# A change to a kernel

A Trainium2 kernel in Tile. Each change is traced through the code before it is run; then its result is given, and at the end why.

## The inputs

From the reference program:

~~~python
D_MODEL = 1024
BATCH = 1
SEQ = 512
DEPTH = 1
EPS = 1e-6
A_HEAD_DIM = 64
A_HEADS_PER_GROUP = 4
A_GROUPS = ((128, 1), (512, 4), (2048, 16))
A_HEADS = A_HEADS_PER_GROUP * len(A_GROUPS)
A_WIDTH = A_HEADS * A_HEAD_DIM
A_OUT = A_HEADS_PER_GROUP * A_HEAD_DIM
A_ROT_DIM = A_HEAD_DIM // 4
A_ROPE_THETA = 500000.0
B_HEADS = 8
B_NOPE = 64
B_ROPE = 32
B_QK = B_NOPE + B_ROPE
B_V = 64
B_Q_RANK = 512
B_KV_RANK = 256
B_ROPE_THETA = 10000.0
B_BLOCK = 128
B_OUT = B_HEADS * B_V
D_FF = 4 * D_MODEL
IN_A = 3 * A_WIDTH
IN_B = B_Q_RANK + B_KV_RANK + B_ROPE
IN_G = 2 * D_MODEL
IN_TOTAL = IN_A + IN_B + IN_G
CHUNK = 64
Q_BLOCK = 128
NEG_BIG = -1e30
EXP_CLIP = 60.0
D_MIX = D_MODEL
N_MIXERS = 4
GROUP_W = D_MIX // N_MIXERS
S5_CH = 16
S5_GROUPS = GROUP_W // S5_CH
S5_STATE = 64
S5_DT_MIN = 1e-3
S5_DT_MAX = 1e-1
HG_HEADS = 4
HG_DH = GROUP_W // HG_HEADS
FOX_HEADS = 4
FOX_DH = GROUP_W // FOX_HEADS
ML_HEADS = 4
ML_DH = GROUP_W // ML_HEADS
ML_CONV = 4
F32 = jnp.float32
def setup_inputs(seed=0):
    out = dict(first_inputs(seed))
    for name, value in second_inputs(seed + 1).items():
        if name != "x":
            out[name + "_2"] = value
    return out
def setup_inputs(seed=0):
    import zlib
    import numpy as np
    out = dict(_drawn_inputs(seed))
    spreads = {}
    factors = {'b_gate': 7.981,
     's5_lambda_re_2': 64.0,
     's5_c_re_2': 2.726,
     'mix_gain_2': 5.301,
     'ln_mix_pre_2': 3.481,
     'ln_mix_post_2': 4.694,
     'ln_ffn_pre_2': 4.369,
     'ln_ffn_post_2': 22.994,
     's5_b_re_2': 2.791,
     's5_b_im_2': 2.947,
     's5_c_im_2': 5.696}
    for name, (base, spread) in spreads.items():
        noise = np.random.default_rng([zlib.crc32(name.encode()), seed]).standard_normal(out[name].shape)
        drawn = base * np.exp(spread * noise) if base else spread * noise
        out[name] = jnp.asarray(drawn.astype(out[name].dtype))
    for name, factor in factors.items():
        out[name] = (out[name] * factor).astype(out[name].dtype)
    return out
~~~

## The kernel

This version passes the check below. Parts that the changes do not touch are left out, as marked.

~~~python
import math
from contextlib import ExitStack, contextmanager
import numpy as np
import concourse.bass as bass
import concourse.tile as tile
from concourse import mybir
from concourse._compat import with_exitstack
F32 = mybir.dt.float32
F32R = mybir.dt.float32r
BF16 = mybir.dt.bfloat16
U32 = mybir.dt.uint32
I32 = mybir.dt.int32
# ... lines 13 to 24 left out
def _units():
# ... lines 26 to 29 left out
    for g in range(3):
        for nm in ("q", "k", "v"):
# ... lines 32 to 34 left out
            for h, (k0, n) in enumerate(TMK[len(c)]):
                u[f"A{nm}{g}", h] = ("w_in", rows(k0, n), c)
# ... lines 37 to 101 left out
    c, s = np.cos(ang).astype(f), np.sin(ang).astype(f)
    return np.concatenate([c, c, -s, s], axis=1)
def _consts():
    c = {}
    c["ident"] = np.eye(128, dtype=np.float32)
    c["ones"] = np.ones((128, 128), np.float32)
    t = np.arange(128)
    c["tri"] = (t[:, None] <= t[None, :]).astype(np.float32)
    c["ropeA"] = np.concatenate(
        [_rope(_perm(g)[128 * j:128 * j + 128], 500000.0, 16) for g in range(2) for j in range(4)], 1)
    c["ropeB"] = np.concatenate([_rope(np.arange(128 * j, 128 * j + 128), 10000.0, 32) for j in range(4)], 1)
    c["ropeS"] = np.concatenate([_rope(_shift_tok(b), 10000.0, 32) for b in range(5)], 1)
    q = np.arange(128)[:, None]
    kk = np.arange(256)[None, :]
    k1 = kk[:, 0:128]
    ok = [abs(kk - q) <= 64, abs(kk - 64 - q) <= 64, abs(k1 - q) <= 64, (k1 - q) % 4 == 0, k1 <= q]
    ms = [np.where(o, 0.0, NEG) for o in ok]
    c["mask"] = np.concatenate(ms, 1).astype(np.float32)
    return c
CONSTS = _consts()
COFF = {}
_n = 0
for _k, _v in CONSTS.items():
    COFF[_k] = (_n, _v.shape[1])
    _n += _v.shape[1]
NCST = _n
P2 = {"lre": 8, "lim": 8, "ldt": 8, "bre": 128, "bim": 128, "cre": 128, "cim": 128, "d": 8, "gb": 12,
      "conv": 16, "wglu": 512}
P2OFF = {}
_n = 0
for _k, _c in P2.items():
    P2OFF[_k] = (_n, _c)
    _n += _c
NP2 = _n
def _hmasks():
    s = np.arange(128)[:, None] % 64
    t = np.arange(64)[None, :]
    m = [s == t]
    for L in (1, 2, 4, 8, 16, 32):
        m.append((s // (2 * L) == t // (2 * L)) & ((s // L) % 2 == 0) & ((t // L) % 2 == 1))
    return np.concatenate(m, 1).astype(np.uint32)
def pack(inp):
    inp = {k: np.asarray(v) for k, v in inp.items()}
    inp = {k: (v[0] if k.endswith("_2") else v) for k, v in inp.items()}
    wp = np.empty(WTOTAL, np.float32)
    for k, (w, r, c) in UNITS.items():
        a = inp[w]
        o = UOFF[k]
        n = 128 * len(r) * len(c)
        c0 = c[0]
        cs = slice(c0, c0 + len(c)) if c == list(range(c0, c0 + len(c))) else c
        blk = np.stack([a[i:i + 128][:, cs] for i in r], 1)
        wp[o:o + n] = blk.reshape(-1)
    pv = np.zeros((128, NPV), np.float32)
    for k, (o, n) in PV.items():
        pv[:, o:o + n] = inp[k].reshape(n, 128).T
    xT = np.ascontiguousarray(inp["x"].reshape(T, KD, 128).transpose(2, 1, 0))
    cst = np.concatenate([CONSTS[k] for k in COFF], 1)
    p2 = np.zeros((128, NP2), np.float32)
    def put(k, a):
        o, n = P2OFF[k]
        p2[0:a.shape[0], o:o + n] = a.reshape(a.shape[0], n)
    def gn(a):
        return a.reshape((8, 2) + a.shape[1:]).transpose((1, 2, 0) + tuple(range(3, a.ndim + 1))).reshape(
            (128, 8) + a.shape[2:])
    put("lre", gn(inp["s5_lambda_re_2"]))
    put("lim", gn(inp["s5_lambda_im_2"]))
    put("ldt", gn(np.broadcast_to(inp["s5_log_dt_2"][:, None], (16, 64))))
    put("bre", gn(inp["s5_b_re_2"]))
    put("bim", gn(inp["s5_b_im_2"]))
    put("cre", gn(inp["s5_c_re_2"].transpose(0, 2, 1)))
    put("cim", gn(inp["s5_c_im_2"].transpose(0, 2, 1)))
    put("d", np.ascontiguousarray(inp["s5_d_2"].reshape(8, 32).T))
    put("gb", np.broadcast_to(inp["gate_bias_2"][None, :], (128, 12)))
    put("conv", inp["mlstm_conv_w_2"].reshape(4, 4, 128).transpose(2, 1, 0))
    put("wglu", inp["s5_w_glu_2"].reshape(2, 128, 256).transpose(1, 0, 2))
    return {"xT": xT, "wp": wp, "pv": pv, "cst": np.ascontiguousarray(cst), "p2": p2, "hm": _hmasks()}
@with_exitstack
def program(ctx: ExitStack, tc: tile.TileContext, A, out):
    nc = tc.nc
# ... lines 182 to 188 stand in the diff
    gpool = ctx.enter_context(tc.tile_pool(name="glob", bufs=1))
    psum = ctx.enter_context(tc.tile_pool(name="ps", bufs=1, space=bass.MemoryType.PSUM))
    dram = ctx.enter_context(tc.tile_pool(name="scr", bufs=1, space=bass.MemoryType.DRAM))
    class CTX:
        pass
    @contextmanager
    def phase(name, **bufs):
        with ExitStack() as st:
            CTX.bufs = bufs
            for a, n in (("cp", "c"), ("sp", "s"), ("up", "u")):
                setattr(CTX, a, st.enter_context(tc.tile_pool(name=f"{n}_{name}", bufs=1, reuse_waits="tile")))
            yield
    def u(nm="u", dt=F32, tag="u"):
        if tag in GLOBAL:
            return gpool.tile([128, 512], dt, name=nm, tag=tag, bufs=GLOBAL[tag])
        return CTX.up.tile([128, 512], dt, name=nm, tag=tag, bufs=CTX.bufs[tag])
    def acc():
        return psum.tile([128, 512], F32, name="acc", tag="acc", bufs=4)
    def mps():
        return psum.tile([128, 512], F32, name="mps", tag="mps", bufs=2)
    def ops():
        return psum.tile([128, 512], F32, name="ops", tag="ops", bufs=2)
    def small(n, nm="s", bufs=8, p=128):
        return CTX.sp.tile([p, n], F32, name=nm, tag=f"s{nm}", bufs=bufs)
    pv = cp.tile([128, NPV], F32, name="pv")
    nc.scalar.dma_start(out=pv, in_=A["pv"])
    nr, nm_ = COFF["ropeA"][0], COFF["mask"][0]
    cst = cp.tile([128, nr], F32, name="cstt")
    def cv(k):
        o, n = COFF[k]
        return cst[:, o:o + n]
    ident, ones, tri = (cv(n) for n in ("ident", "ones", "tri"))
    identb = cp.tile([128, 128], BF16, name="identb")
    def pvc(k, i=0, n=1):
        o, _ = PV[k]
        return pv[:, o + i:o + i + n]
    def wload(keys, pieces=1, between=None, eng=DVE):
        tiles = []
        for key in keys:
            _, r, c = UNITS[key]
            n = len(r) * len(c)
            new = lambda nm, dt, bufs: wpool.tile([128, 1024], dt, name=nm, tag=nm, bufs=bufs)[:, 0:n]
            tiles.append((new("wraw", F32, WB[0]), new("whi", F32R, WB[1]), new("wlo", F32R, WB[1]),
                          UOFF[key], n, len(r)))
        for p in range(pieces):
            cut = lambda n: slice(p * n // pieces, (p + 1) * n // pieces)
            for raw, hi, lo, o, n, nk in tiles:
                nc.sync.dma_start(out=raw[:, cut(n)],
                                  in_=A["wp"][o:o + 128 * n].rearrange("(p n) -> p n", p=128)[:, cut(n)])
            if between is not None:
                between(p)
            for raw, hi, lo, o, n, nk in tiles:
                s = cut(n)
                ACT.copy(hi[:, s], raw[:, s])
                eng.tensor_tensor(lo[:, s], raw[:, s], hi.bitcast(F32)[:, s], op=OP.subtract)
        v = lambda t, nk: t.rearrange("p (k n) -> p k n", k=nk)
        return [(v(hi, nk), v(lo, nk)) for raw, hi, lo, o, n, nk in tiles]
    def wunit(*key):
        return wload([key[0] if len(key) == 1 else key])[0]
    def ktiles(units, col=0, n=128):
        return [(hi[:, k, col:col + n], lo[:, k, col:col + n]) for hi, lo in units for k in range(hi.shape[1])]
    def wtile(keys, eng=DVE):
        return ktiles([wload([key], eng=eng)[0] for key in keys])
    def wrows(nm, n, eng=DVE):
        return ktiles([wload([(nm, h)], eng=eng)[0] for h in range(len(TMK[n]))], 0, n)
    def mm3(ps, w, x, first, last):
        PE.matmul(ps, lhsT=w[0], rhs=x[0], start=first, stop=False)
        PE.matmul(ps, lhsT=w[0], rhs=x[1], start=False, stop=False)
        PE.matmul(ps, lhsT=w[1], rhs=x[0], start=False, stop=last)
    def split(src, scale=None, tag="u", nm="sp"):
        hi, lo = u(nm + "h", F32R, tag=tag), u(nm + "l", F32R, tag=tag)
        if scale is None:
            ACT.copy(hi, src)
            DVE.tensor_tensor(lo, src, hi.bitcast(F32), op=OP.subtract)
        else:
            ACT.activation(hi, src, AF.Copy, scale=scale)
            DVE.scalar_tensor_tensor(lo, src, scale, hi.bitcast(F32), op0=OP.mult, op1=OP.subtract)
        return hi, lo
    def last_pe():
        return next(i for i in reversed(nc.cur_bb.bb.instructions) if i.engine == mybir.EngineType.PE)
    ALL = slice(0, T)
    HALF = (slice(0, 256), slice(256, 512))
    def lin(ps, w, xs, ts=ALL, ks=None):
        n = len(xs)
        for k in ks or range(n):
            mm3(ps, w[k], (xs[k][0][:, ts], xs[k][1][:, ts]), k == 0, k == n - 1)
    def lin_fm(xs, keys, eng=DVE):
        ps = acc()
        lin(ps, wtile(keys, eng), xs)
        return ps
    @contextmanager
    def in_order(engine):
        ins = nc.cur_bb.bb.instructions
        mark = ins[-1]
        yield
        start = next(k for k in reversed(range(len(ins))) if ins[k] is mark) + 1
        prev = None
        for i in [i for i in ins[start:] if i.engine == engine]:
            if prev is not None:
                tc.add_manual_dep(i, prev.name, mybir.DependencyInfo(
                    mybir.DependencyClass.NoSync, mybir.DependencyReason.DATA), reason="in order")
            prev = i
    def woven(steps, hooks):
        with in_order(mybir.EngineType.PE):
            for i, st in enumerate(steps):
                st()
                if i + 1 in hooks:
                    hooks[i + 1]()
            for i in sorted(hooks):
                if i > len(steps):
                    hooks[i]()
    def layer(ms, keys, xs, sink, first=0, carry=None, last=0, post=None, nxt=None, ahead=(), late=None):
        n = len(xs)
        head, body, tail = ms[:first], ms[first:len(ms) - last], ms[len(ms) - last:]
# ... lines 303 to 311 stand in the diff
                    for m in ms:
                        if fresh:
                            ws[m] = wtile(keys(m), POOL)
                        ps[m, h] = half(len(ps))
                    for i, (k, m) in enumerate(steps):
                        mm(ps[m, h], ws[m], k, HALF[h])()
                        if i + 1 in hooks:
                            hooks[i + 1]()
                def sinks(ms, h):
                    for m in ms:
# ... lines 322 to 328 stand in the diff
                    run(B, 0, True, by_m(B), {})
                else:
                    run(B[:1], 0, True, by_m(B[:1]), {})
                    before.apply(HALF[1], pre, pre.sums(HALF[0]), WEAVE[1])
                    run(B[1:], 0, True, by_m(B[1:]), {10: lambda: pre.spread(HALF[0])})
                sinks(head if pre.R else B, 0)
                run(B, 1, False, by_k(B), {})
                if not pre.R:
                    sinks(B, 1)
                run(A, 1, True, by_m(A), {3: lambda: each(pre.sums(HALF[1])), 13: lambda: pre.spread(HALF[1])}
                    if pre.R else {})
                sinks(head if pre.R else A, 1)
        if late is not None:
            late()
        for i, m in enumerate(body):
            if i < len(ahead):
                ps, w = ahead[i]
                lin(ps, w, xs, ks=range(n - 2, n))
            else:
                ps = lin_fm(xs, keys(m))
            sink(m, ps, ALL)
        if tail:
            ws = {m: wtile(keys(m)) for m in tail}
            pss = {m: acc() for m in tail}
            for m in tail:
# ... lines 354 to 360 stand in the diff
    class Fill:
        def __init__(self, lag=1):
            self.plan, self.later = [], [None] * lag
        def __call__(self, n=1):
            for _ in range(n):
                f = None
                while self.plan:
                    f = next(self.plan[0], 0)
                    if f != 0:
                        break
                    f = None
                    self.plan.pop(0)
                self.later.append(f)
                f = self.later.pop(0)
                if f is not None:
                    f()
    def lin_tm(ps, xs, pick, w, c0, n):
        K = len(xs)
        for k in range(K):
            wh, wl = w[k]
            xh, xl = pick(xs[k][0]), pick(xs[k][1])
            mm3(ps, (xh, xl), (wh[:, c0:c0 + n], wl[:, c0:c0 + n]), k == 0, k == K - 1)
    class SumSq:
        def __init__(self):
            self.t, self.seen, self.extra = None, set(), {}
        def add(self, src, ts=ALL, eng=None, keep=False):
            if self.t is None:
                self.t = gpool.tile([128, 512], F32, name="ss", tag="ss", bufs=3)
            n = (ts.start, ts.stop)
            if n == (0, T):
                if not self.seen:
                    self.seen = {(h.start, h.stop) for h in HALF}
                    ACT.activation(self.t, src, AF.Square)
                else:
                    for h in HALF:
                        self.add(src[:, h], h, eng)
            elif n not in self.seen:
                self.seen.add(n)
                ACT.activation(self.t[:, ts], src, AF.Square)
            else:
                s = gpool.tile([128, 256], F32, name="sq", tag="sq", bufs=4)
                ACT.activation(s, src, AF.Square)
                if keep:
                    self.extra.setdefault(ts.start, []).append(s)
                else:
                    (eng or DVE).tensor_tensor(self.t[:, ts], self.t[:, ts], s, op=OP.add)
        def sums(self, picks=None, ts=ALL):
            ps = mps()
            if picks is None:
                parts = []
                for h in HALF:
                    if ts.start <= h.start < ts.stop:
                        for t in (0, 128):
                            parts.append([self.t[:, h.start + t:h.start + t + 128]] +
                                         [e[:, t:t + 128] for e in self.extra.get(h.start, ())])
            else:
                parts = [[p(self.t)] for p in picks]
            for i, p in enumerate(parts):
                for n, a in enumerate(p):
                    PE.matmul(ps[0:a.shape[1], i:i + 1], lhsT=a, rhs=ones[:, 0:1], start=(n == 0),
                              stop=(n == len(p) - 1))
            return ps[:, 0:len(parts)]
    def each(steps):
        for _ in steps:
            pass
    def rsq(dst, src, n, pre=None):
        each(rsq_steps(dst, src, n, pre))
    def rsq_steps(dst, src, n, pre=None):
        m, c = dst.shape
        w = cp.tile([128, 64], F32, name="rsq", tag="rsq", bufs=3)
        x, y, t, d = (w[0:m, 16 * i:16 * i + c] for i in range(4))
        if pre is None:
            DVE.tensor_scalar(x, src, 1.0 / n, EPS, op0=OP.mult, op1=OP.add)
        else:
            for i in range(c):
                DVE.tensor_scalar(x[:, i:i + 1], src[:, i:i + 1], pre[1][:, i:i + 1], EPS, op0=OP.mult, op1=OP.add)
        yield
        DVE.tensor_scalar(d.bitcast(I32), x.bitcast(I32), -0.5, 1597463007.0, op0=OP.mult, op1=OP.add)
        DVE.tensor_scalar(y, x, -0.5, None, op0=OP.mult)
        yield
        for last in (False, False, True):
            if c > 4:
                DVE.tensor_tensor(t, d, d, op=OP.mult)
                yield
                DVE.tensor_tensor(t, t, y, op=OP.mult)
            else:
                for i in range(c):
                    e = slice(i, i + 1)
                    DVE.scalar_tensor_tensor(t[:, e], d[:, e], y[:, e], d[:, e], op0=OP.mult, op1=OP.mult)
            if last and pre is not None:
                DVE.tensor_tensor(d, d, pre[0], op=OP.mult)
            yield
            DVE.scalar_tensor_tensor(dst if last else d, t, 1.5, d, op0=OP.add, op1=OP.mult)
            yield
    def spread(r, n=4):
        ps = mps()
        for i in range(n):
            PE.matmul(ps[:, 128 * i:128 * i + 128], lhsT=r[:, i:i + 1].to_broadcast([128, 128]), rhs=ident,
                      start=True, stop=True)
        return ps
    class Post:
        def __init__(self, gk, old, new, pre=None):
            self.gk, self.old, self.new, self.pre, self.ss = gk, old, new, pre, SumSq()
            self.ys = [u("y", tag="h") for _ in range(8)]
        def sink(self, m, ps, ts, part=None):
            y = self.ys[m][:, ts]
            if part is None:
                ACT.copy(y, ps)
            else:
                DVE.tensor_tensor(y, ps, part, op=OP.add)
            self.ss.add(ps if part is None else y, ts, POOL, keep=(m == 7))
        def sums(self, ts):
            j0, n = ts.start // 128, (ts.stop - ts.start) // 128
            self.r = r = cp.tile([128, 4], F32, name="rpost", tag="rpost", bufs=4)[:, 0:n]
            sums = self.ss.sums(ts=ts)
            if self.pre is None:
                yield from rsq_steps(r, sums, D)
            else:
                p = self.pre[:, j0:j0 + n]
                q = cp.tile([128, 4], F32, name="rpost2", tag="rpost2", bufs=2)[:, 0:n]
                DVE.scalar_tensor_tensor(q, p, 1.0 / D, p, op0=OP.mult, op1=OP.mult)
                yield from rsq_steps(r, sums, D, (p, q))
        def spread(self, ts):
            self.R = spread(self.r, 2)[:, 0:256]
        def apply(self, ts, nxt, steps=(), at=0):
            ys = [y[:, ts] for y in self.ys]
            hs = []
            for m in (0, 4):
                h = gpool.tile([128, 4, 256], F32, name="hr", tag="hr", bufs=2)
                nc.sync.dma_start(out=h, in_=self.old[:, m:m + 4, ts])
                hs += [h[:, i] for i in range(4)]
            todo = []
            for m in range(10):
                if m < 8:
                    todo.append(lambda m=m: DVE.tensor_tensor(ys[m], ys[m], self.R, op=OP.mult))
                if 1 <= m < 9:
                    todo.append(lambda m=m: self.add(m - 1, ts, ys[m - 1], hs[m - 1], nxt))
                if m >= 2 and nxt is not None:
                    todo.append(lambda m=m: nxt.low(self.ys[m - 2], m - 2, ts))
            steps = iter(steps)
            with in_order(mybir.EngineType.DVE):
                for i, f in enumerate(todo):
                    f()
                    if i >= at:
                        next(steps, None)
                each(steps)
            if nxt is not None and ts.start:
                for m in range(8):
                    nc.sync.dma_start(out=self.new[:, m, :], in_=self.ys[m])
        def add(self, m, ts, y, h, nxt):
            DVE.scalar_tensor_tensor(y, y, pvc(self.gk, m), h, op0=OP.mult, op1=OP.add)
            if nxt is not None:
                nxt.high(self.ys[m], m, ts)
            else:
                nc.sync.dma_start(out=self.new[:, m, ts], in_=y)
    class Pre:
        def __init__(self, gk):
            self.gk, self.ss = gk, SumSq()
            self.xs = [(u("xh", F32R, tag="xs"), u("xl", F32R, tag="xs")) for _ in range(KD)]
            self.r = cp.tile([128, 4], F32, name=f"r_{gk}")
            self.R = None
        def high(self, h, k, ts):
            ACT.activation(self.xs[k][0][:, ts], h[:, ts], AF.Copy, scale=pvc(self.gk, k))
            self.ss.add(h[:, ts], ts, POOL, keep=(k >= 6))
        def low(self, h, k, ts):
            hi, lo = self.xs[k]
            DVE.scalar_tensor_tensor(lo[:, ts], h[:, ts], pvc(self.gk, k), hi.bitcast(F32)[:, ts],
                                     op0=OP.mult, op1=OP.subtract)
        def rows(self):
            self.R = u("R")
        def sums(self, ts):
            yield from rsq_steps(self.r[:, ts.start // 128:ts.stop // 128], self.ss.sums(ts=ts), D)
        def spread(self, ts):
            ACT.copy(self.R[:, ts], spread(self.r[:, ts.start // 128:ts.stop // 128], 2)[:, 0:256])
    def rope(X, tab, rot, eng):
        m, h = X.shape[0:2]
        half = rot // 2
        t = small(256, "rope", 2)[0:m]
        t1 = t[:, 0:h * rot].rearrange("p (h r) -> p h r", h=h)
        t2 = t[:, h * rot:2 * h * rot].rearrange("p (h r) -> p h r", h=h)
        b = lambda a: a[:, None, :].to_broadcast([m, h, a.shape[1]])
        eng.tensor_tensor(t1, X, b(tab[:, 0:rot]), op=OP.mult)
        eng.tensor_tensor(t2[:, :, 0:half], X[:, :, half:rot], b(tab[:, rot:rot + half]), op=OP.mult)
        eng.tensor_tensor(t2[:, :, half:rot], X[:, :, 0:half], b(tab[:, rot + half:2 * rot]), op=OP.mult)
        eng.tensor_tensor(X, t1, t2, op=OP.add)
    def tokpick(g, j):
        if g == 0:
            return lambda a: a[:, 128 * j:128 * j + 128]
        return lambda a: a[:, j:T:4]
    def mix1(new):
        H = [u("H", tag="h") for _ in range(KD)]
        ropes = CTX.cp.tile([128, nm_ - nr], F32, name="ropes")
        maskb = CTX.cp.tile([128, 768], BF16, name="maskb")
        def rp(k, i, n):
            o = COFF[k][0] - nr + i * n
            return ropes[:, o:o + n]
        xs = []
        ssx = SumSq()
        def inputs(p):
            for k in (2 * p, 2 * p + 1):
                nc.sync.dma_start(out=H[k], in_=A["xT"][:, k, :])
                xs.append(split(H[k], pvc("norm_mix_pre", k), tag="xs", nm="x"))
        NZ = 3
        ws = [ktiles([w]) for w in wload([("Bz", m) for m in range(NZ)], 4, inputs)]
        nc.sync.dma_start(out=cst, in_=A["cst"][:, 0:nr])
        nc.sync.dma_start(out=ropes, in_=A["cst"][:, nr:nm_])
        nc.gpsimd.dma_start(out=maskb, in_=A["cst"][:, nm_:nm_ + 768])
        POOL.tensor_copy(identb, ident)
        zp = [acc() for _ in range(NZ)]
        for k in range(KD):
            for m in range(NZ):
                mm3(zp[m], ws[m][k], xs[k], k == 0, k == KD - 1)
        zs, ssz = [], [SumSq(), SumSq()]
        def zsink(m, ps):
            sc = pvc("mla_q_norm", m) if m < 4 else pvc("mla_kv_norm", m - 4)
            zs.append(split(ps, sc, nm="z", tag="z"))
            ssz[m // 4].add(ps)
        for k in range(KD):
            ssx.add(H[k])
        for m in range(NZ):
            zsink(m, zp[m])
        for m in range(NZ, 6):
            zsink(m, lin_fm(xs, [("Bz", m)]))
        def shpick(b):
            lo, hi = max(128 * b - 64, 0), min(128 * b + 64, T)
            return lambda a: a[:, lo:hi]
        picks = [tokpick(g, j) for g in range(2) for j in range(4)] + [shpick(b) for b in range(5)]
        rps = ssx.sums(picks)
        r_tm = CTX.cp.tile([128, 13], F32, name="r_tm")
        rsq(r_tm[:, 0:8], rps[:, 0:8], D)
        rsq(r_tm[0:64, 8:13:4], rps[0:64, 8:13:4], D)
        rsq(r_tm[:, 9:12], rps[:, 9:12], D)
        RX = u("RX")
        ACT.copy(RX, spread(r_tm))
        zps = mps()
        for c in range(2):
            for j in range(4):
                PE.matmul(zps[:, 4 * c + j:4 * c + j + 1], lhsT=ssz[c].t[:, 128 * j:128 * j + 128],
                          rhs=ones[:, 0:1], start=True, stop=True)
        rho = CTX.cp.tile([128, 8], F32, name="rho")
        r2 = small(4, "r2", 1)
        DVE.tensor_tensor(r2, r_tm[:, 0:4], r_tm[:, 0:4], op=OP.mult)
        for c in range(2):
            q = rho[:, 4 * c:4 * c + 4]
            DVE.tensor_tensor(q, zps[:, 4 * c:4 * c + 4], r2, op=OP.mult)
            rsq(q, q, (512, 256)[c])
            DVE.tensor_tensor(q, q, r_tm[:, 0:4], op=OP.mult)
# ... lines 608 to 610 left out
        for m in range(8):
# ... lines 612 to 621 left out
            POOL.tensor_tensor(ta, ta, tb, op=OP.add)
            mix.append(split(ta, 0.5, tag="g", nm="mx"))
        po = Post("norm_mix_post", A["xT"], new)
        pre = Pre("norm_mlp_pre")
        layer(list(range(8)), lambda m: [("out", m)], mix, po.sink, last=TAIL, post=po, nxt=pre)
        return po, pre
    def mixers1(xs, zs, r_tm, rho, RX, rp, maskb, shpick):
# ... lines 629 to 632 left out
        def proj_v(g):
# ... lines 634 to 636 left out
            for j in range(5 if g == 0 else 4):
# ... lines 638 to 647 left out
                if g == 0:
                    kp = small(32, "kp", 3)
                    ACT.activation(kp[0:m], ps[0:m, 256:288], AF.Copy, scale=r_tm[0:m, rc:rc + 1])
                    rope(kp[0:m, None, :], rp("ropeS", j, 64)[0:m], 32, POOL)
# ... lines 652 to 656 left out
        def proj_qk(g, nm):
            us = wrows(f"A{nm}{g}", 256)
            res = QKV[g][nm] = [u(f"{nm}T", tag="g"), u(f"{nm}T", tag="g")]
            tps = {}
            for j in range(4):
# ... lines 662 to 667 left out
                rope(t.rearrange("p (h d) -> p h d", h=4)[:, :, 0:16], rp("ropeA", 4 * (g > 0) + j, 32), 16, POOL)
# ... lines 669 to 689 left out
        def rows_b():
            DVE.tensor_scalar(rq, rho[:, 0:4], sB, None, op0=OP.mult)
            ACT.copy(RK, spread(rho[:, 4:8]))
# ... lines 693 to 809 left out
        def weights_a():
# ... lines 811 to 830 left out
            for (g, jp), o in OG.items():
                x = 4 * (g > 0) + 2 * jp
                ov = o.rearrange("p (j h d) -> p j h d", j=2, h=4)
                POOL.tensor_tensor(ov, ov, w[:, x:x + 2, g, :, None].to_broadcast([128, 2, 4, 64]), op=OP.mult)
# ... lines 835 to 948 left out
    def groups(sizes, tiles, xs, sink, carry, down, hid, post, nxt, between=()):
        n0 = 0
        lead = 0
        part = add_part(post)
        for g, n in enumerate(sizes):
# ... lines 954 to 961 left out
            layer(list(range(8)), lambda m: [down(m, g)], [hid[m] for m in ms],
                  lambda m, ps, ts: part(g, last, m, ps, ts), last=TAIL if last else 0, post=post, nxt=nxt)
# ... lines 964 to 974 left out
    def ffn1(carry, old, new, between):
# ... lines 976 to 978 left out
        def sink(key, ps, ts):
# ... lines 980 to 986 left out
            POOL.tensor_tensor(a, a, a, op=OP.mult)
            DVE.tensor_tensor(lo, a, hi.bitcast(F32), op=OP.subtract)
        def stats():
            DVE.tensor_scalar(r2, pre.ss.sums(), 1.0 / D, EPS, op0=OP.mult, op1=OP.add)
# ... lines 991 to 997 left out
    def cmul(re, im, ar, ai, br, bi, t, eng=POOL):
# ... lines 999 to 1004 left out
    class S5:
        def scalars(self):
            n5 = P2OFF["gb"][0]
            self.p2 = p2 = CTX.cp.tile([128, n5], F32, name="p2")
            nc.scalar.dma_start(out=p2, in_=A["p2"][:, 0:n5])
# ... lines 1010 to 1074 left out
        def maps(self, hb):
# ... lines 1076 to 1080 left out
            for t in VP + CP + [C0]:
                POOL.memset(t, 0.0)
            def pad(dst, i, src, neg=False):
                d = dst.rearrange("p (b i e q) -> p b i e q", b=4, i=4, e=2)
                for e in range(2):
                    r = slice(64 * e, 64 * e + 64)
                    POOL.tensor_scalar(d[r, :, i, e, :], src[r], -1.0 if neg else 1.0, 0.0, op0=OP.mult, op1=OP.add)
# ... lines 1088 to 1130 left out
            POOL.memset(self.TM[hb], 0.0)
# ... lines 1132 to 1135 left out
        def tables(self):
            f = lambda t: t.rearrange("p (b c) -> p b c", b=4)
            cur = self.ph[1]
            for hb in range(2):
                self.RH[hb] = u("rh", tag="g")
                for c in range(2):
                    self.CT[c][hb] = u("ct", tag="g")
                    POOL.memset(f(self.CT[c][hb])[:, :, 0:1], 1.0 - c)
                DVE.tensor_copy(f(self.RH[hb]), self.rho4[:, 4 * hb:4 * hb + 4, None].to_broadcast([128, 4, 128]))
                POOL.memset(f(self.RH[hb])[:, :, 0:1], 0.0)
# ... lines 1146 to 1157 left out
    def mix2(carry, old, new, s5):
        o2, ow = P2OFF["gb"][0], P2OFF["wglu"][0]
        p2, wglu = CTX.cp.tile([128, ow - o2], F32, name="p2b"), u("wglu")
        nc.gpsimd.dma_start(out=p2, in_=A["p2"][:, o2:ow])
        nc.gpsimd.dma_start(out=wglu, in_=A["p2"][:, ow:ow + 512])
        causal = CTX.cp.tile([128, 128], BF16, name="causal")
        nc.gpsimd.dma_start(out=causal, in_=A["cst"][:, nm_ + 768:nm_ + 896])
        hm = u("hm", U32)[:, 0:448]
        nc.gpsimd.dma_start(out=hm, in_=A["hm"])
        one256 = CTX.cp.tile([128, 256], F32, name="one256")
        POOL.memset(one256, 1.0)
# ... lines 1169 to 1186 left out
        layer(list(range(8)), lambda m: [("out2", m)], Y, po.sink, ahead=ahead, late=lambda: NC.end(1),
              last=TAIL, post=po, nxt=nxt)
        return po, nxt
    def mixers2(xs, rt, rh, RX, first, s5, p2, pc, wglu, causal, hm, one256):
# ... lines 1191 to 1226 left out
        def s5_in(hb):
# ... lines 1228 to 1240 left out
            POOL.tensor_tensor(t[0], t[0], t[1], op=OP.add)
            POOL.tensor_tensor(t[2], t[2], t[3], op=OP.subtract)
# ... lines 1243 to 1249 left out
            for x in X:
                POOL.memset(f4(x)[:, :, 0:1], 0.0)
            POOL.tensor_tensor(f4(X[0])[:, :, 1:128], f4(t[0])[:, :, 0:127], f4(t[2])[:, :, 0:127], op=OP.subtract)
            POOL.tensor_tensor(f4(X[1])[:, :, 1:128], f4(t[1])[:, :, 0:127], f4(t[3])[:, :, 0:127], op=OP.add)
# ... lines 1254 to 1279 left out
        def s5_norm():
            r = small(4, "r5", 1)
            rsq(r, ssa.sums(), 4 * 256)
            return r
        def s5_end(r):
            RA = spread(r)
# ... lines 1286 to 1305 left out
        def decay(m):
# ... lines 1307 to 1314 left out
            POOL.tensor_tensor(w, w, l1, op=OP.subtract)
# ... lines 1316 to 1327 left out
        def coarse(m):
            b64[m] = hscan(m, 64)
            for L in (256, 128, 64):
# ... lines 1331 to 1337 left out
                POOL.tensor_tensor(e4[:, :, 0], b4[:, :, 0], end[:, :, None].to_broadcast([128, n, L]),
# ... lines 1339 to 1358 left out
        def gates_1():
# ... lines 1360 to 1365 left out
            POOL.memset(FC, 0.0)
# ... lines 1367 to 1414 left out
        def mv_sink(j, ps):
            POOL.memset(MV[j][:, :, 64:65], 1.0)
# ... lines 1417 to 1426 left out
        def fox_sink(nm):
            r1, r2, sg, sc = {"fq": (64, 96, 1.0, 0.125), "fk": (96, 64, -1.0, 1.0)}[nm]
            def sink(m, ps):
                for e in range(2):
# ... lines 1431 to 1433 left out
                    POOL.memset(t[64:97], 0.0)
                    DVE.scalar_tensor_tensor(t[0:64], ps[rr], sc, RX[rr], op0=OP.mult, op1=OP.mult)
                    ACT.activation(t[r1:r1 + 1], Frow[32 * h:32 * h + 1], AF.Copy, scale=sg)
                    POOL.memset(t[r2:r2 + 1], 1.0)
# ... lines 1438 to 1520 left out
        def level(L):
            o_ = []
            for m in range(2):
# ... lines 1524 to 1528 left out
                POOL.tensor_tensor(v3(E), v3(b64[m]), ref, op=OP.subtract)
# ... lines 1530 to 1536 left out
        class Headnorm:
# ... lines 1538 to 1555 left out
            def end(self, i):
# ... lines 1557 to 1561 left out
                for a in range(2):
                    g = pvc("mix_gain_2", self.gi + a)
                    hi, lo = (x[:, HALF[i]] for x in self.res[a])
# ... lines 1565 to 1573 left out
        def d_scores(h, ncm, blocks, ST):
            m, e = h // 2, h % 2
            rr = slice(64 * e, 64 * e + 64)
            for i in blocks:
# ... lines 1578 to 1587 left out
                POOL.affine_select(out=E[:, 0:128], in_=E[:, 0:128], pattern=[[1, 128]], compare_op=OP.is_ge,
# ... lines 1589 to 1636 left out
        plan.extend([tm("hi", hi_sink, 268, POOL), tm("mv", mv_sink, 256, POOL), tm("fv", fv_sink, 256, POOL)])
# ... lines 1638 to 1712 left out
        POOL.memset(half, 0.5)
# ... lines 1714 to 1775 left out
    def ffn2(carry, old, new):
# ... lines 1777 to 1798 left out
        po.spread(HALF[1])
        po.apply(HALF[1], None)
# ... lines 1801 to 1823 left out
~~~

## The check

Each version is built for the chip and then run in the instruction-level simulator with its race detector on. The run must end, and the outputs must be finite and agree with the reference within bounds. A version can fail by a data race, a semaphore race, a deadlock, NaN or inf, wrong values, a read of memory that it has not written, or a refusal by the build. The simulator fills memory that was never written with NaN and refuses most reads of bytes that still belong to an earlier tile. Tile gives a tile its slot at its first write; tiles of one tag take their slots in the order in which the code first writes them, while other ready work may be reordered; a deadlock over slots is found when the kernel is built.

## Change 1, to the kernel above

~~~diff
--- before.py
+++ after.py
@@ -182,7 +182,7 @@
     PE, ACT, DVE, POOL = nc.tensor, nc.scalar, nc.vector, nc.gpsimd
     GLOBAL = {"xs": 16, "h": 8, "g": 18}
     WB = (3, 5)
-    WEAVE = (6, 8)
+    WEAVE = (12, 3)
     HEAD, TAIL = 6, 3
     cp = ctx.enter_context(tc.tile_pool(name="cst", bufs=1))
     wpool = ctx.enter_context(tc.tile_pool(name="w", bufs=1))
@@ -303,9 +303,9 @@
         mm = lambda ps, w, k, ts: lambda: mm3(ps, w[k], (xs[k][0][:, ts], xs[k][1][:, ts]), k == 0, k == n - 1)
         if head:
             before, pre = carry
-            A, B = head[:len(head) // 2], head[len(head) // 2:]
+            A, B = head[:4], head[4:]
             half = lambda i: (ops if i in spare else acc)()[:, 0:256]
-            spare = (4, 5, 10, 11)
+            spare = (4, 5, 9, 10)
             with in_order(mybir.EngineType.PE):
                 ps, ws = {}, {}
                 def run(ms, h, fresh, steps, hooks):
@@ -322,7 +322,7 @@
                         sink(m, ps[m, h], HALF[h])
                 by_k = lambda ms: [(k, m) for k in range(n) for m in ms]
                 by_m = lambda ms: [(k, m) for m in ms for k in range(n)]
-                run(A, 0, True, by_k(A), {20: lambda: before.spread(HALF[1])})
+                run(A, 0, True, by_k(A), {22: lambda: before.spread(HALF[1])})
                 if not pre.R:
                     before.apply(HALF[1], pre)
                     sinks(A, 0)
@@ -354,7 +354,7 @@
                 lin(pss[m][:, HALF[0]], ws[m], xs, HALF[0])
                 sink(m, pss[m][:, HALF[0]], HALF[0])
             woven([mm(pss[m][:, HALF[1]], ws[m], k, HALF[1]) for m in tail for k in range(n)],
-                  {3: lambda: each(post.sums(HALF[0])), 13: lambda: post.spread(HALF[0])})
+                  {6: lambda: each(post.sums(HALF[0])), 15: lambda: post.spread(HALF[0])})
             for m in tail:
                 sink(m, pss[m][:, HALF[1]], HALF[1])
             post.apply(HALF[0], nxt, post.sums(HALF[1]), WEAVE[0])
~~~

### Trace

1. The hunks in order:
 - `WEAVE = (12, 3)` moves the points where statistics steps join the vector work of `apply`.
 - `A, B = head[:4], head[4:]` changes the head split, hence the weights held (`whi`/`wlo`) and the PSUM order.
 - `spare = (4, 5, 9, 10)` chooses which half-width accumulators use tag `ops` rather than `acc`.
 - The `before.spread(HALF[1])` hook moves from step 20 to 22.
 - The tail hooks move from 3 and 13 to 6 and 15.

2. WEAVE. With `nxt` set, `todo` holds 8 + 8 + 8 = 24 entries.
 - At 12, the pulls begin at entry 12, and `each(steps)` runs whatever is left.
 - At 3 the pulls begin at entry 3 with `pre.sums(HALF[0])`. Its squares come from the previous layer's `post.apply(HALF[0], nxt, ...)`. Its PE matmuls follow those of `B[:1]`, which read only `HALF[0]` of `xs`. No cycle back to `apply(HALF[1])` appears.
 - Could `post.sums(HALF[1])` replace a row still in use? It rebinds `self.r`, but `self.R` was already made by the tail's spread. Closed.

3. Split: `HEAD = 6`, so A has 4 members and B has 2. PSUM: `ps[m, h] = half(len(ps))` evaluates the length before insertion.
 - First half: A takes indices 0, 1, 2, 3, all `acc` (bufs=4). B takes 4, 5, both `ops` (bufs=2).
 - Second half: B takes 6, 7 in `acc`. A takes 8 in `acc`, 9 and 10 in `ops`, 11 in `acc`.
 - Each half therefore uses four `acc` and two `ops`. The new `spare` fits, and at 256 fp32 columns each output fits one bank.

4. Weights: `WB = (3, 5)`.
 - A by k needs four `whi`/`wlo` pairs at once, within five. `B[:1]` takes the fifth and `B[1:]` reuses an A slot whose matmuls come earlier in the PE chain.
 - At the second half B keeps two pairs. A's first three reloads take the other three slots, and the fourth waits for a B pair.
 - Does that close a loop? `run(B, 1, False, ...)` is ahead of `run(A, 1, True, ...)` on PE and needs none of the reloads. Closed.

5. Hook counts now that lengths differ. `pre.xs` has `KD` = 8 pairs (`xT` has 1024/128), so n = 8.
 - `run(A, 0, ...)`: 32 steps, so 22 fires.
 - `run(A, 1, ...)`: 32 steps, so 3 and 13 fire.
 - Tail: 3 * 8 = 24 steps, so 6 and 15 fire, sums before spread.
 - `run(B[1:], 0, True, by_m(B[1:]), {10: lambda: pre.spread(HALF[0])})`: `B[1:]` formerly had two members and 16 steps. It now has one and 8 steps.

6. Is hook 10 still called? In `run` the only call is `if i + 1 in hooks: hooks[i + 1]()`, with `i + 1` going 1, 2, ... 8. Unlike `woven`, `run` has no closing loop for hooks past the end; its next line is `def sinks(ms, h):`. So `pre.spread(HALF[0])` is never issued.

7. What did it write? `ACT.copy(self.R[:, ts], spread(...))` with `ts = HALF[0]` fills columns 0 to 255 of R.
 - `rows` makes only `self.R = u("R")`, without a write. The remaining printed call on `pre` is `13: lambda: pre.spread(HALF[1])`, which fills 256 to 511.
 - The reciprocal roots in `pre.r` are still computed, but nothing broadcasts them into those columns.

8. Who reads columns 0 to 255? Immediately after comes `sinks(head if pre.R else B, 0)`, calling `sink(m, ps[m, h], HALF[h])`. The R branch delays all six sinks until after the spread, which points to sinks that scale by R.
 - The head sink's body and the call to `rows` are left out. However, `mixers2` takes `RX`, and `fox_sink` multiplies by `RX[rr]` across the whole width.
 - The printed code offers no other producer for the first half, so such a read meets bytes that R never wrote. At the half-0 sinks R has had no write at all, hence not even a slot.

9. The branch without R: `before.apply(HALF[1], pre)`, `sinks(A, 0)`, `run(B, 0, True, by_m(B), {})`. It has no hook 10 and the counts of step 3 hold, so it survives the new split. Its matmuls start with `k == 0`; outputs are separate `acc`/`ops` tiles, so the warning in the Trainium skill's PSUM page, that two groups open in one bank and quadrant clear each other's bits, is not met.

10. Forecast: PSUM, weight slots, WEAVE and tail hooks hold. The certain fault is the skipped `pre.spread(HALF[0])` in the branch with R, on every schedule. First met should be a read of R's unwritten first half, with NaN or a builder complaint about a tile without a slot as less likely names for the same fault.

Verdict before the run: it reads memory that it has not written, or goes out of bounds (chance of passing: 4 in 100).

### Result

The version read memory that it had not written, or went out of bounds.

~~~text
RuntimeError: Attempt to read data for sbuf tensor R_8056 (id: 1074) accessed memory that's potentially conflicting with
  - hidl_7534 (line 204, id: 994)
  - hidh_7571 (line 204, id: 999)
~~~

## Trying a fix

Steps 5 to 8 found this fault: hook 10 lies past the 8 steps of `B[1:]`. The message's `R_8056` is the R read without its first half; `hidl_7534` and `hidh_7571` are the conflicting tiles, and line 204 belongs to them. A repair can issue the spread within those steps; the other printed hooks fire.

~~~diff
--- before.py
+++ after.py
@@ -331,5 +331,5 @@
                     run(B[:1], 0, True, by_m(B[:1]), {})
                     before.apply(HALF[1], pre, pre.sums(HALF[0]), WEAVE[1])
-                    run(B[1:], 0, True, by_m(B[1:]), {10: lambda: pre.spread(HALF[0])})
+                    run(B[1:], 0, True, by_m(B[1:]), {8: lambda: pre.spread(HALF[0])})
                 sinks(head if pre.R else B, 0)
                 run(B, 1, False, by_k(B), {})
~~~

With one member and n = 8, hook 8 fires after the last step, before `sinks(head if pre.R else B, 0)`, so R gets columns 0 to 255 before they are read. `pre.sums(HALF[0])` has by then been exhausted by `apply`. The spread needs an `mps` slot, which the first statistics step, the last read of the `pre.sums(HALF[0])` tile, frees without waiting on later PE work. The remaining risk is a slot loop through left-out code, hidden by the first fault; it looks small. Chance of passing: 88 in 100.

The patched version passed the check.

The run confirms that issuing the spread within the 8 steps is enough; the patched version was not run on a chip. It does not show which read failed: that the sinks read R is a guess at left-out lines. The patch cures the fault and keeps every line of the change. It gives up matmuls of `B[1:]` issued after the spread. A closing loop in `run`, as in `woven`, is another place to mend.

## Why change 1 failed

The rule that decides the case comes from the code: a hook in `run` fires only at a step that exists, and nothing issues the ones left over. Before the change the even split of `HEAD = 6` gave `B[1:]` two members, and their 16 steps covered hook 10.

A chip would be harmed too (not run): no printed instruction fills those columns, so stale bytes would probably scale results, as the sinks that read R are left out.

The trace in hindsight. The forecast was right. Step 6 decided it, on step 5's count. Recounted and holding: 24 `todo` entries, the 4 `acc` and 2 `ops` per half, the weight slots, 32 steps for A. Step 5's "Tail: 3 * 8" holds where that layer has 8 inputs; the `groups` layers' size is left out, and `woven` runs late hooks anyway. Step 8 rested on left-out sinks and the `rows` call. Its "not even a slot" is unsettled: the message shows that R had an address in the built program, but not which read failed. The patched version keeps the new split, `spare`, WEAVE and hooks 22, 6 and 15, and passes, so the simulator raises no objection to those.

To carry over. When a change alters how a list is divided, recount the steps of every loop whose hooks are keyed by step number, and check whether a hook beyond the last step is run or silently dropped.
